# A change to a kernel

A Trainium2 kernel in raw Bass. Each change is traced through the code before it is run; then its result is given, and at the end why.

## The inputs

From the reference program:

~~~python
D_MODEL = 2048
BATCH = 1
SEQ = 256
DEPTH = 1
HEAD_DIM = 64
N_MIX_HEADS = D_MODEL // HEAD_DIM
A_HEADS = 3 * N_MIX_HEADS // 8
B_GROUPS = N_MIX_HEADS // 4
C_HEADS = N_MIX_HEADS - A_HEADS - B_GROUPS
A_WIDTH = A_HEADS * HEAD_DIM
B_WIDTH = B_GROUPS * HEAD_DIM
C_WIDTH = C_HEADS * HEAD_DIM
D_MIX = A_WIDTH + B_WIDTH + C_WIDTH
DILATED_PATTERNS = ((128, 1), (512, 4), (2048, 16))
BLOCK = 128
REL_BUCKETS = 32
REL_MAX_DISTANCE = 2048
CHUNK = 128
W_LORA = 64
A_LORA = 64
G_LORA = 256
C_LORA = W_LORA + A_LORA + G_LORA
C_IN_COLS = 3 * C_WIDTH + C_LORA
RWKV_GN_EPS = 64e-5
MEM_TOKENS = 256
MEM_HEADS = 4
MEM_HEAD_DIM = 128
MEM_INNER = MEM_HEADS * MEM_HEAD_DIM
D_FF = 5632
CONV_WIDTH = 3
IN_COLS = 3 * A_WIDTH + 2 * B_WIDTH + C_IN_COLS
NORM_EPS = 1e-6
NEG_INF = -1e30
DEPTH_2 = 2
HEAD_DIM_2 = 128
WINDOW = 128
RMS_EPS = 1e-6
NEG_INF_2 = -1e30
SWA_HEADS = 8
SWA_KV_HEADS = 2
SWA_WIDTH = SWA_HEADS * HEAD_DIM_2
SWA_KV_WIDTH = SWA_KV_HEADS * HEAD_DIM_2
def setup_inputs(seed=0):
    out = dict(first_inputs(seed))
    for name, value in second_inputs(seed + 1).items():
        if name != "x":
            out[name + "_2"] = value
    return out
def setup_inputs(seed=0):
    import zlib
    import numpy as np
    out = dict(_drawn_inputs(seed))
    spreads = {}
    factors = {'rwkv_a0': 3.366,
     'rwkv_k_k': 8.0,
     'rwkv_ln_bias': 8.0,
     'ffn_conv_b': 7.701,
     'norm_g_2': 8.0,
     'swa_sink_2': 8.0,
     'mla_q_norm_2': 8.0,
     'mla_w_uq_2': 3.237,
     'mla_kv_norm_2': 8.0,
     'diff_lambda_2': 2.766,
     'diff_subln_2': 8.0,
     'final_norm_2': 2.865}
    for name, (base, spread) in spreads.items():
        noise = np.random.default_rng([zlib.crc32(name.encode()), seed]).standard_normal(out[name].shape)
        drawn = base * np.exp(spread * noise) if base else spread * noise
        out[name] = jnp.asarray(drawn.astype(out[name].dtype))
    for name, factor in factors.items():
        out[name] = (out[name] * factor).astype(out[name].dtype)
    return out
~~~

## The kernel

This version passes the check below. Parts that the changes do not touch are left out, as marked.

~~~python
from contextlib import ExitStack
import math
import numpy as np
import concourse.bass as bass
from concourse import mybir
F32 = mybir.dt.float32
F32R = mybir.dt.float32r
I32 = mybir.dt.int32
ALU = mybir.AluOpType
ACT = mybir.ActivationFunctionType
AX = mybir.AxisListType
P = 128
S = 256
TB = S // P
D = 2048
KB = D // P
HD = 64
# ... lines 18 to 20 left out
M_H, M_D = 4, 128
# ... lines 22 to 28 left out
LAYERS = 2
# ... lines 30 to 43 left out
    def __init__(self, chain, pe="", act="", dve="", pool=""):
# ... lines 45 to 56 left out
    def __init__(self, count, name, src, groups, tok=None, ch=None, n_cols=512, units=4, kb=4,
                 wide=None):
        self.name, self.src, self.groups, self.tok, self.ch = name, src, groups, tok, ch
# ... lines 60 to 78 left out
def weave(main, fill):
    for _ in main:
        next(fill, None)
def run(part):
    for _ in part:
        pass
# ... lines 85 to 98 left out
def hybrid_two_blocks(nc, I, out):
    with ExitStack() as ctx:
# ... lines 101 to 114 left out
        ARENA = 22400
        arena = sb("arena", [P, ARENA])
# ... lines 117 to 124 left out
        PS = ctx.enter_context(nc.psum_tensor("PS", [P, 8, 512], F32))
# ... lines 126 to 137 left out
        def ar(at, *dims):
            return view(arena, at, dims)
# ... lines 140 to 146 left out
        def col(n):
            a = small_at[0]
            small_at[0] += n
            assert small_at[0] <= 512
            return small[:, a:a + n]
# ... lines 152 to 155 left out
        SQUARES = 4096
        GAINS = 20352
# ... lines 158 to 164 stand in the diff
        gains = ar(GAINS, D)
        y, y_ff = ar(0, TB, D), ar(Y_FF, TB, D)
        squares = ar(SQUARES, TB, D)
# ... lines 168 to 177 left out
        hi_made, lo_made, unit_used, act_evac, dve_evac, squared, gained = (
            new(n) for n in ("hi_made", "lo_made", "unit_used", "act_evac", "dve_evac", "squared", "gained"))
        x_squared, added, first_tap, taps, gelu_made, gated_made, ff_hi, ff_lo = (
# ... lines 181 to 193 left out
        ST_MEM_K = Stage(count, "mem_k", w_cols(I["mem_wkv"][0], 0), 1, ch=(0, 512))
# ... lines 195 to 204 left out
        ST_MEM_Q = Stage(count, "mem_q", w_cols(I["mem_wq"][0], 0), 1, ch=(0, 512))
        ST_MEM_O = Stage(count, "mem_o", lambda g, j: mem_o_rows[:, :, g * 512:(g + 1) * 512], 4, tok=(0, 512), units=1)
        ST_UP = Stage(count, "ffn_up", lambda g, j: tuple(w_up[:, 4 * j:4 * j + 4, bass.ds(g * S + a, S)]
                                                          for a in (0, D_FF)), FB // 2, ch=(0, 512), wide=0)
        ST_DOWN = Stage(count, "ffn_down", w_cols(I["ffn_w_down"][0], 0), 4, tok=(0, 512), units=FB // 4)
        ST2 = []
        for layer in range(LAYERS):
# ... lines 212 to 228 left out
            def plus(self, by, k):
                return k if self.i is None else self.i * by + k
# ... lines 231 to 236 left out
        def end_of(st):
            return Group(st, st.groups - 1)
        def load_units(sp, q, first=0, end=None):
# ... lines 240 to 272 left out
        def group_scalar(act, q, before=None, made=0):
# ... lines 274 to 284 left out
        def group_vector(dve, q, before=None, made=0, between=iter(())):
# ... lines 286 to 304 left out
        def last_vector(dve, q):
            evac_vector(dve, q)
            if q.st.vector_mid:
                q.st.vector_mid(dve, q)
            if q.st.vector_end:
                q.st.vector_end(dve, q)
        def products_scalar(act, st, before=None, made=0, more=False, opening=None, ahead=None, ends=True):
# ... lines 312 to 318 left out
        def products_vector(dve, st, before=None, made=0, more=False, opening=None, ahead=None, scale=iter(()),
                            ends=True):
# ... lines 321 to 335 left out
        def multiply(pe, q, j, row=None):
# ... lines 337 to 383 left out
        def products_tensor(pe, st, opening=None, row=None):
            if opening:
                yield from opening
            for g in range(1 if opening else 0, st.groups):
                for j in range(st.units):
                    multiply(pe, Group(st, g), j, row if g == 1 and j == 0 else None)
                    yield
# ... lines 391 to 393 left out
            def scalar(act, q):
                d = dst_a(q.g)
                act.activation(d, PS[:, 2 * q.parity, :size(d)], ACT.Copy).then_inc(act_evac, 1)
            def vector(dve, q):
                d = dst_b(q.g)
                dve.tensor_copy(d, PS[:, 2 * q.parity + 1, :size(d)]).then_inc(dve_evac, 1)
            st.scalar_evac, st.vector_evac = scalar, vector
        def scaled_evac(st, dst_a, dst_b, scale):
            def scalar(act, q):
                d = dst_a(q.g)
                act.wait_ge(scale.pool, scale["rstd"])
                act.activation(d, PS[:, 2 * q.parity, :size(d)], ACT.Copy, scale=scale.rstd[:, 0:1]).then_inc(act_evac, 1)
            def vector(dve, q):
                d = dst_b(q.g)
                dve.wait_ge(scale.pool, scale["rstd"])
                dve.tensor_scalar(d, PS[:, 2 * q.parity + 1, :size(d)], scale.rstd[:, 1:2], None, ALU.mult)\
                   .then_inc(dve_evac, 1)
# ... lines 411 to 414 left out
            def scalar(act, q):
                act.activation(half(q.g, 0), blocks_in(PS[:, 2 * q.parity, :], 2), ACT.Copy).then_inc(act_evac, 1)
            def vector(dve, q):
                dve.wait_ge(scale.dve, scale["row"])
                row = scale.row.unsqueeze(1).to_broadcast([P, 2, S])
                dve.tensor_tensor(half(q.g, 1), blocks_in(PS[:, 2 * q.parity + 1, :], 2), row, ALU.mult)
                dve.wait_ge(act_evac, q.number(1))
                dve.tensor_tensor(half(q.g, 0), half(q.g, 0), row, ALU.mult).then_inc(dve_evac, 1)
            st.scalar_evac, st.vector_evac = scalar, vector
        def scaled_to_tokens(st, dst, col0, scale):
            scaled_evac(st, lambda g: dst[:, 0, bass.ds(g * 512 + col0, 512)],
                        lambda g: dst[:, 1, bass.ds(g * 512 + col0, 512)], scale)
        def to_tokens(st, dst, col0):
            plain_evac(st, lambda g: dst[:, 0, bass.ds(g * 512 + col0, 512)],
                       lambda g: dst[:, 1, bass.ds(g * 512 + col0, 512)])
        def wide_sums(q, half, c0=0, n=4):
            return PS[:, q.bank + c0:q.bank + c0 + n, half * S:(half + 1) * S]
        def blocks_in(ap, n):
            return ap.rearrange("p (c n) -> p c n", c=n)
# ... lines 434 to 437 left out
            def scalar(act, q):
                act.activation(blocks_in(dst(q.g), n), wide_sums(q, 0, 0, n), ACT.Copy).then_inc(act_evac, 1)
# ... lines 440 to 449 left out
            def scalar(act, q):
                act.activation(blocks_in(dst(q.g), n), wide_sums(q, 0, 0, n), ACT.Copy).then_inc(act_evac, 1)
            def vector(dve, q):
                d = blocks_in(dst(q.g), n)
                dve.wait_ge(act_evac, q.number(1))
                dve.tensor_tensor(d, d, wide_sums(q, 1, 0, n), ALU.add).then_inc(dve_evac, 1)
            st.scalar_evac, st.vector_evac = scalar, vector
        def to_channels(st, at, blk0):
            if st.wide is not None:
                wide_evac(st, lambda g: arena[:, bass.ds(g * 1024 + (at + blk0 * S), 2 * st.ch[1])])
                return
            plain_evac(st, lambda g: arena[:, bass.ds(g * 1024 + (at + blk0 * S), 512)],
                       lambda g: arena[:, bass.ds(g * 1024 + (at + blk0 * S + 512), 512)])
# ... lines 463 to 469 left out
        ST_BC.scalar_evac, ST_BC.vector_evac = bc_scalar, bc_vector
# ... lines 471 to 480 left out
        ST_VB.scalar_evac, ST_VB.vector_evac = vb_scalar, vb_vector
# ... lines 482 to 490 left out
            def scalar(act, q):
                bank = PS[:, 2 * q.parity, :]
                act.activation(chunk(squares, 0, q.g), bank, ACT.Square, accum_out=ssq4[:, 0, bass.ds(q.g, 1)])
                act.activation(chunk(cat, 0, q.g), bank, ACT.Copy).then_inc(act_evac, 1)
            def vector(dve, q):
                bank = PS[:, 2 * q.parity + 1, :]
                dve.tensor_tensor(chunk(y, 1, q.g), bank, ga(q.g), ALU.mult)
                dve.tensor_copy(chunk(cat, 1, q.g), bank).then_inc(dve_evac, 1)
            def scalar_end(act, q):
                act.wait_ge(dve_evac, q.number(1))
                act.activation(chunk(squares, 1, q.g), chunk(cat, 1, q.g), ACT.Square,
                               accum_out=ssq4[:, 1, bass.ds(q.g, 1)]).then_inc(squared, 1)
            def vector_end(dve, q):
                dve.wait_ge(act_evac, q.number(1))
                dve.tensor_tensor(chunk(y, 0, q.g), chunk(cat, 0, q.g), ga(q.g), ALU.mult).then_inc(gained, 1)
# ... lines 506 to 512 left out
            def scalar(act, q):
                bank = PS[:, 2 * q.parity, :]
                act.activation(chunk(0, q.g), bank, ACT.Copy)
                act.activation(ar(FF_JUNK, 512), bank, ACT.Square, accum_out=ssq4[:, 0, bass.ds(q.g, 1)])\
                   .then_inc(act_evac, 1)
            def vector(dve, q):
                dve.tensor_copy(chunk(1, q.g), PS[:, 2 * q.parity + 1, :]).then_inc(dve_evac, 1)
            def scalar_end(act, q):
                act.wait_ge(dve_evac, q.number(1))
                act.activation(ar(FF_JUNK + 512, 512), chunk(1, q.g), ACT.Square,
                               accum_out=ssq4[:, 1, bass.ds(q.g, 1)]).then_inc(squared, 1)
            def vector_end(dve, q):
                dve.wait_ge(act_evac, q.number(1))
                dve.tensor_tensor(chunk(0, q.g), chunk(0, q.g), ga(q.g), ALU.mult)
                dve.wait_ge(squared, sums0 + q.c + 1)
                dve.tensor_tensor(chunk(1, q.g), chunk(1, q.g), ga(q.g), ALU.mult).then_inc(gained, 1)
            st.scalar_evac, st.vector_evac, st.scalar_end, st.vector_end = scalar, vector, scalar_end, vector_end
        ssq4 = [col(TB * 4).rearrange("p (t g) -> p t g", t=TB) for _ in range(3)]
# ... lines 531 to 535 left out
        norm_chain, turn_chain = Chain(new, "norm"), Chain(new, "turn")
        CHUNKS = (slice(0, 512), slice(512, 1024), slice(1024, 2048))
        def norm_job():
            j = Steps(norm_chain, act="sq0 a0 a1 a2", dve="sq1 mean b0 b1 b2", pool="rstd")
            j.ssq, j.rstd = col(2), col(2)
            return j
        def add_job():
            j = Steps(norm_chain, dve="sum mean x00 x01 x10 x11", pool="rstd")
            j.rstd = col(2)
            return j
        def added_norm_job(add):
            j = Steps(norm_chain, act="sq a0 a1 a2", dve="sum mean b0 b1 b2", pool="rstd")
            j.add, j.ssq, j.rstd = add, col(2 * TB), col(2)
            return j
        def summed_norm_job(steps=dict(act="a0 a1 a2", dve="sum mean b0 b1 b2", pool="rstd")):
            j = Steps(norm_chain, **steps)
            j.add, j.ssq, j.rstd = None, col(TB * 4), col(2)
            return j
# ... lines 554 to 573 left out
        def changed_vector(dve, j, src, scaled):
            yield
            if j.add:
                dve.wait_ge(j.act, j["sq"])
# ... lines 578 to 583 left out
        def quarters_add_job():
# ... lines 585 to 593 stand in the diff
                j.row, j.tile = ar(row_at, S), ar(tile_at, TB, P)
# ... lines 595 to 597 left out
        def quarters_ready(add):
            def ready(pe, k):
                if k % 4 == 0:
                    pe.wait_ge(add.dve, add[f"x{k // 4}"])
            return ready
        def quarters_vector(dve, j, y=y):
# ... lines 604 to 619 left out
        def mean_vector(dve, j, ssq):
            dve.tensor_reduce(j.rstd, ssq, AX.X, ALU.add).then_inc(j.dve, 1)
            dve.wait_ge(j.dve, j["sum"])
            dve.tensor_scalar(j.rstd, j.rstd, 1.0 / D, EPS, ALU.mult, ALU.add).then_inc(j.dve, 1)
# ... lines 624 to 635 left out
        def scale_vector(dve, j):
            if j.add:
                dve.wait_ge(j.act, j["sq"])
            mean_vector(dve, j, j.ssq.rearrange("p (t g) -> p t g", t=TB))
            yield
            yield from scale_row_vector(dve, j, ROW_BANK)
# ... lines 642 to 664 left out
        def rows_gpsimd(pool, j):
            pool.wait_ge(j.dve, j["mean"])
            power_minus_half(pool, j.rstd, 2).then_inc(j.pool, 1)
        def turn_job(n_blocks=KB, single=True):
            pairs = range(n_blocks // 2)
            per = [f"{2 * n + i}" for n in pairs for i in range(2)] if single else [f"{n}" for n in pairs]
            j = Steps(turn_chain, pe=" ".join(f"t{n}" for n in pairs), act=" ".join(f"hi{n}" for n in per),
                      dve=" ".join(f"lo{n}" for n in per))
            j.n_blocks, j.single, j.end = n_blocks, single, j.dve1
            return j
        def turn_bank(n):
            return 4 + n % 4
        def turn_pair_tensor(pe, j, n, block, ready=None):
# ... lines 678 to 708 left out
        def opening_tensor(pe, st, j, block, ready=None):
# ... lines 710 to 718 left out
        def opening_scalar(act, st, j, gain=None, rows=iter(()), made=1):
# ... lines 720 to 731 left out
        def opening_vector(dve, st, j, gain=None, rows=iter(()), made=1):
# ... lines 733 to 744 left out
        def unscaled_opening_scalar(act, st, j, gain, squares=iter(()), made=1):
# ... lines 746 to 762 left out
        def unscaled_opening_vector(dve, st, j, gain, quarters=iter(()), made=1):
# ... lines 764 to 778 left out
        def rows_ready(nj):
            def ready(pe, k):
                if k in (0, 4, 8):
                    pe.wait_ge(nj.act, nj[f"a{k // 4}"])
                    pe.wait_ge(nj.dve, nj[f"b{k // 4}"])
            return ready
        def blocks_of(rows):
            return lambda t, k: rows[:, t, k * P:(k + 1) * P]
        def gain_of(name):
            return lambda k: par(name, k)
        def add_vector(dve, j, ssq, y=y):
# ... lines 790 to 803 left out
        def prepare_tensor(pe):
# ... lines 805 to 865 left out
        def gating_tensor(pe):
# ... lines 867 to 925 left out
                dve.tensor_reduce(st["mean"][:, t_:t_ + 1], z_b[:, t_, B_W:], AX.X, ALU.add).then_inc(sgu.dve, 1)
            dve.wait_ge(sgu.dve, sgu["mean1"])
            dve.tensor_scalar(st["mean"], st["mean"], 1.0 / B_W, None, ALU.mult).then_inc(sgu.dve, 1)
# ... lines 929 to 931 left out
                dve.tensor_scalar(z_b[:, t_, B_W:], z_b[:, t_, B_W:], st["mean"][:, t_:t_ + 1], None, ALU.subtract)\
# ... lines 933 to 1009 left out
        zeros = [Steps(lane["chain"], pool="state products") for lane in rk_lanes]
# ... lines 1011 to 1018 left out
            j = Steps(lane["chain"],
                      pe="low lora nsum nbc bonus0 bonus pair0 pair1 pair2 pair3 bt mt "
                         + " ".join((f"xt{l} " if l > 1 else "") + f"m{l} n{l}" for l in range(1, 7))
                         + " s0r s0m state s1r s1m out" + (" fgate" if inside else ""),
                      act="sig_e sig_a sq nb end f0 f1 g0 g1 h0 h1 hh btc " + " ".join(f"xc{l}" for l in range(2, 7))
                          + " r0 st0 st1 r1 y0 y1" + (" fsq" if inside else ""),
# ... lines 1025 to 1333 left out
        def finish_vector(dve, j, made, bank, mean, var, sq, vb_, at0=0, gates_made=None):
# ... lines 1335 to 1394 left out
            j = Steps(head_lanes[n % 2]["chain"], pe="scores turned mixed", act="exp0 exp1 copied",
                      dve="max0 max1 neg recip put0 put1")
            j.kind, j.h, j.lane = "head", n, head_lanes[n % 2]
            side_jobs.append(j)
        a_norm = Steps(head_lanes[1]["chain"], act="sq", pool="rstd", dve="sq1 mean x0 x1")
        a_norm.kind, a_norm.lane, a_norm.ssq, a_norm.rstd = "norm", head_lanes[1], col(2), col(2)
# ... lines 1401 to 1403 left out
            j = Steps(lane["chain"], pe="fgate", act="fsq", dve=FIN_DVE, pool=FIN_POOL)
# ... lines 1405 to 1547 left out
        def heads(lanes, n, name, pairs, scale, v, put, put_steps, bias=None, sink=None, put_act=""):
# ... lines 1549 to 1566 left out
                    j = Steps(lane["chain"], pe=job["pe"], act=job["act"], dve=job["dve"])
# ... lines 1568 to 1602 left out
        def head_scalar(act, j):
            job, bank, s_, p_ = j.job, j.lane["bank"], j.lane["s"], j.lane["p"]
            nm, den = j.lane["nm"], j.lane["den"]
            src = s_ if job["bias"] else PS[:, bank, :]
            yield
# ... lines 1608 to 1615 stand in the diff
            yield
            act.wait_ge(j.pe, j["turned"])
            act.activation(s_, PS[:, bank, :], ACT.Copy).then_inc(j.act, 1)
# ... lines 1619 to 1622 left out
        def head_vector(dve, j):
            job, bank, s_ = j.job, j.lane["bank"], j.lane["s"]
            nm, den = j.lane["nm"], j.lane["den"]
# ... lines 1626 to 1634 left out
            dve.tensor_reduce(nm, src.rearrange("p (t k) -> p t k", t=TB), AX.X, ALU.max).then_inc(j.dve, 1)
            dve.wait_ge(j.dve, j["max"])
            if job["sink"] is not None:
                dve.tensor_scalar(nm, nm, job["scale"], job["sink"], ALU.mult, ALU.max).then_inc(j.dve, 1)
# ... lines 1639 to 1649 stand in the diff
                dve.wait_ge(j.act, j["expsink"])
                dve.tensor_tensor(den, den, j.lane["ex"], ALU.add).then_inc(j.dve, 1)
                dve.wait_ge(j.dve, j["den"])
            else:
                dve.wait_ge(j.act, j["exp1"])
            dve.reciprocal(den, den).then_inc(j.dve, 1)
# ... lines 1656 to 1661 left out
        def lane_jobs(part, e, made):
            for j in made:
# ... lines 1664 to 1676 stand in the diff
        def mem_starts(pe):
            pe.wait_ge(act_evac, ST_MEM_Q.G1)
            pe.wait_ge(dve_evac, ST_MEM_Q.G1)
# ... lines 1680 to 1684 left out
        def channel(name, g, half, c, k=0):
            at_ = PARAM_AT[name] + (k * 2 + half) * FB + c
            return params[:, bass.ds(g * 2 + at_, 1)]
        def up_scalar(act, q):
# ... lines 1689 to 1703 stand in the diff
                half, c = m // 2, m % 2
                last = act.activation(conv[:, q.parity, m, :], rows_up[:, q.parity, m, :], ACT.Identity,
                                      scale=channel("conv_w", q.g, half, c, 2), bias=channel("conv_b", q.g, half, c))
            last.then_inc(first_tap, 1)
        def conv_vector(dve, q):
            dve.wait_ge(first_tap, q.plus(2, q.c + 1))
            for back in (1, 2):
                if back == 2:
                    dve.wait_ge(taps, q.plus(4, 2 * q.c + 1))
# ... lines 1713 to 1722 left out
        def gate_vector(dve, q):
            dve.wait_ge(gelu_made, q.plus(2, q.c + 1))
            dve.tensor_tensor(act_ff[:, bass.ds(q.g * (2 * S), 2 * S)],
                              conv[:, q.parity, 0:2, :].rearrange("p c n -> p (c n)"),
                              conv[:, q.parity, 2:4, :].rearrange("p c n -> p (c n)"), ALU.mult).then_inc(gated_made, 1)
        ST_UP.scalar_evac, ST_UP.vector_evac = up_scalar, up_vector
        ST_UP.scalar_mid, ST_UP.vector_mid = conv_scalar, conv_vector
        ST_UP.scalar_end, ST_UP.vector_end = gate_scalar, gate_vector
        UP_TURNS = (ST_UP.groups - 2) // 2
        def up_sync(sp):
            load_units(sp, Group(ST_UP, 0))
            with sp.Fori(0, UP_TURNS) as i:
# ... lines 1735 to 1750 stand in the diff
            run(group_scalar(act, Group(ST_UP, 1), before=Group(ST_UP, 0)))
            run(group_scalar(act, Group(ST_UP, 2), before=Group(ST_UP, 1)))
            with act.Fori(0, UP_TURNS - 1) as i:
# ... lines 1754 to 1763 stand in the diff
                run(group_vector(dve, Group(ST_UP, 4, i), before=Group(ST_UP, 3, i)))
            run(group_vector(dve, end_of(ST_UP), before=Group(ST_UP, ST_UP.groups - 2)))
# ... lines 1766 to 1794 left out
        def down_first_vector(dve):
            before = end_of(ST_UP)
            for j in range(ST_DOWN.units):
# ... lines 1798 to 1805 left out
                elif j == 3:
# ... lines 1807 to 1812 stand in the diff
        SINK, LAM, SUBLN, TRIG, INV, POS = 21504, 21512, 21768, 21896, 22024, 22056
# ... lines 1814 to 1817 left out
        AV, AG, CQ, CKV, KR, BG, CV, CG = 0, 256, 1280, 1664, 1920, 1984, 2496, 3008
# ... lines 1819 to 1888 left out
        def places_gpsimd(pool):
            pool.wait_ge(pos_in, 64)
# ... lines 1891 to 1901 stand in the diff
            xs = x[:, 1, bass.ds(q.g * 512, 512)]
            dve.tensor_tensor(xs, xs, PS[:, 2 * q.parity + 1, :], ALU.add).then_inc(dve_evac, 1)
        def out2_vector_end(dve, q):
            dve.wait_ge(act_evac, q.number(1))
            xs = x[:, 0, bass.ds(q.g * 512, 512)]
            dve.tensor_tensor(xs, xs, y2[:, bass.ds(q.g * 512, 512)], ALU.add).then_inc(gained, 1)
        def squares_of(layer):
            def scalar_end(act, q):
                ssq = rows_norm[layer].ssq
                if layer or q.c:
                    act.wait_ge(x_squared, 4 * layer + q.c)
                for t in (1, 0):
                    if t:
                        act.wait_ge(dve_evac, q.number(1))
                    else:
                        act.wait_ge(gained, 12 + 4 * layer + q.c + 1)
                    last = act.activation(ar(X_JUNK + 512 * t, 512), x[:, t, bass.ds(q.g * 512, 512)], ACT.Square,
                                          accum_out=ssq[:, 4 * t + q.g:4 * t + q.g + 1])
                last.then_inc(x_squared, 1)
            return scalar_end
# ... lines 1922 to 1934 stand in the diff
        qr, rot = ar(QR, TB, 5, 64), ar(ROT, TB, 6, 64)
        RANKS = ((CQ, 3, "q_norm", cq_t), (CKV, 2, "kv_norm", ckv_t))
        L2 = []
        for layer in range(LAYERS):
# ... lines 1939 to 2225 left out
        def mixed_block(t_, k):
            return (ztok[:, t_, AG + k * P:AG + (k + 1) * P] if k < 8 else
                    ztok[:, t_, BG + (k - 8) * P:BG + (k - 7) * P] if k < 12 else
                    diff_out[:, t_, (k - 12) * P:(k - 11) * P])
# ... lines 2230 to 2249 stand in the diff
        def mixer_gain(k):
            return par("attn_gain", k) if k < 6 else par("sgu_gain", k - 6) if k < 10 else 1.0
        def mixer_made(e):
            for lane in rk_lanes + head_lanes:
                e.wait_ge(lane["chain"].dve, lane["chain"].n[2])
        def recurrence_made(e):
            for late in LATE:
                e.wait_ge(late.j.act, late.j["y1"])
            for lane in head_lanes:
                e.wait_ge(lane["chain"].dve, lane["chain"].n[2])
# ... lines 2260 to 2325 left out
        def mixer(e, recur, side):
            run(together(*[one_by_one([recur(e, rk_jobs[b]) for b in (i, i + 3)]) for i in range(3)],
# ... lines 2328 to 2338 stand in the diff
        def diff_rows(dve, layer):
            d, ssq = L2[layer]["diff"], L2[layer]["ssq"]
# ... lines 2341 to 2351 left out
        def _(pe):
# ... lines 2353 to 2366 left out
            fill = prepare_tensor(pe)
            weave(products_tensor(pe, ST_B1), fill)
            fill = together(fill, gating_tensor(pe))
            weave(products_tensor(pe, ST_QK), fill)
            weave(products_tensor(pe, ST_V0), fill)
# ... lines 2372 to 2390 stand in the diff
                weave(products_tensor(pe, st["c_qk"]), fill)
                weave(products_tensor(pe, st["c_vg"]), fill)
# ... lines 2393 to 2400 left out
        def _(act):
# ... lines 2402 to 2421 left out
            rows = rows_scalar(act, n_x, x, cat)
# ... lines 2423 to 2432 left out
            fill = prepare_scalar(act)
            weave(products_scalar(act, ST_B1, before=end_of(ST_VB), more=True), fill)
            fill = together(fill, gating_scalar(act))
            weave(products_scalar(act, ST_QK, before=end_of(ST_B1), more=True), fill)
            weave(products_scalar(act, ST_V0, before=end_of(ST_QK)), fill)
# ... lines 2438 to 2465 stand in the diff
                act.dma_start(w_uq, I["mla_w_uq_2"][layer].rearrange("(k p) n -> p k n", p=P)).then_inc(small_in, 16)
# ... lines 2467 to 2473 left out
                fill = together(gates_scalar(act, layer), ranks_scalar(act, layer))
# ... lines 2475 to 2477 left out
                act.wait_ge(act_evac, st["c_vg"].G1)
                act.wait_ge(dve_evac, st["c_vg"].G1)
                gate = ztok[:, :, CG:CG + 512]
                act.activation(gate, gate, ACT.Silu).then_inc(L2[layer]["diff"].act, 1)
                on_all_lanes(act, lane_scalar, lanes2[layer])
# ... lines 2483 to 2489 stand in the diff
            act.wait_ge(out_done, 64)
        @block.vector
        def _(dve):
            dve.memset(minus_half, -0.5).then_inc(bias_job.dve, 1)
            dve.memset(arena[REL:REL + 1, TBL:TBL + A_H], 1.0).then_inc(bias_job.dve, 1)
            dve.wait_ge(bias_job.pe, bias_job["rows"])
            dve.tensor_copy(arena[0:A_H, WROW:WROW + 384], PS[0:A_H, 7, 0:384]).then_inc(bias_job.dve, 1)
            dve.wait_ge(mem_in, 16)
            rows = rows_vector(dve, n_mem, ar(0, TB, D), cat)
# ... lines 2499 to 2501 left out
            run(products_vector(dve, ST_MEM_K, more=True,
                                opening=opening_vector(dve, ST_MEM_K, t_mem, gain_of("g_src"), rows)))
            dve.wait_ge(x_in, 16)
            dve.wait_ge(t_mem.pe, t_mem.pe1)
            rows = rows_vector(dve, n_x, x, cat)
# ... lines 2507 to 2512 left out
            fill = prepare_vector(dve)
            weave(products_vector(dve, ST_B1, before=end_of(ST_VB), more=True), fill)
            fill = together(fill, gating_vector(dve))
# ... lines 2516 to 2521 left out
            run(products_vector(dve, ST_OUT,
                                opening=gains_then(dve, out_opening_vector(dve)),
# ... lines 2524 to 2537 stand in the diff
                turn_pair_vector(dve, t_o, n)
            dve.wait_ge(gains_in, 32)
# ... lines 2540 to 2565 stand in the diff
                run(products_vector(dve, st["tok_end"], before=end_of(st["tok"]), more=True))
                fill = together(gates_vector(dve, layer), ranks_vector(dve, layer))
# ... lines 2568 to 2571 left out
                ssq = L2[layer]["ssq"]
                for j in lanes_end(lanes2[layer]):
                    dve.wait_ge(j.act, j.act1)
                dve.tensor_scalar(ssq, ssq, 1.0 / P, EPS, ALU.mult, ALU.add).then_inc(d.dve, 1)
                lanes_made(dve, lanes2[layer])
# ... lines 2577 to 2583 stand in the diff
            dve.wait_ge(final.pool, final["rstd"])
            for t, h in HALVES:
# ... lines 2586 to 2589 left out
        def _(pool):
# ... lines 2591 to 2603 left out
            add_gpsimd(pool, add_mem)
            rows_gpsimd(pool, n_ffn)
# ... lines 2606 to 2614 stand in the diff
                for t_ in range(TB):
                    gate = ztok[:, t_, CG:CG + 512].rearrange("p (h n) -> p h n", h=4)
                    pool.tensor_tensor(gate, gate, subln.unsqueeze(1).to_broadcast([P, 4, P]), ALU.mult)\
                        .then_inc(d.pool, 1)
                pool.wait_ge(d.dve, d["mean"])
                power_minus_half(pool, L2[layer]["ssq"], TB * 4).then_inc(d.pool, 1)
            pool.wait_ge(final.dve, final["mean"])
            power_minus_half(pool, final.rstd, 2).then_inc(final.pool, 1)
        @block.sync
        def _(sp):
# ... lines 2625 to 2650 left out
            sp.dma_start(gains, bcast("sandwich_gains", D, D)).then_inc(gains_in, 16)
# ... lines 2652 to 2662 stand in the diff
                for name in ("q", "kv", "tok", "tok_end", "c_qk", "c_vg", "out"):
# ... lines 2664 to 2666 left out
            for h in range(2):
                sp.wait_ge(final.dve, final[f"out1{h}"])
                sp.dma_start(half_row(out_rows, 1, h), half_row(cat, 1, h)).then_inc(out_done, 16)
# ... lines 2670 to 2728 left out
~~~

## The check

Each version is built for the chip and then run in the instruction-level simulator with its race detector on. The run must end, and the outputs must be finite and agree with the reference within bounds. A version can fail by a data race, a semaphore race, a deadlock, NaN or inf, wrong values, a read of memory that it has not written, or a refusal by the build. The simulator fills memory that was never written with NaN and refuses most reads of bytes that still belong to an earlier tile. The race detector takes semaphore waits and drains, with what follows from them, as order. Queue order serves between TensorE's matmuls and transposes, except in the row-tile case below; on another engine it does not order a compute instruction's write after an earlier compute instruction's read, whatever the distance. It also counts as data races, when nothing orders them, two engines on one PSUM bank and 32-partition quadrant, reads included; two matmuls from different row tiles of one tiling mode into one bank and quadrant; and two Pool instructions in which different Q7 cores both read or both write the same 16 partitions, the cores being counted from each operand's start partition. A wait on an engine's compute instruction covers its earlier compute instructions. Most reads of SBUF or PSUM bytes last written under another tensor's name are refused, padding included.

## Change 1, to the kernel above

~~~diff
--- before.py
+++ after.py
@@ -158,7 +158,6 @@
         TBL, ONEHOT, WROW = 21248, 21264, 21648
         SW, SBIAS = 21248, 22272
         CONV, UP_ROWS = 16128, 18176
-        FF_ROW, FF_TILE = 15360, 15616
         FF_JUNK, Y_FF = 14336, 16128
         X_JUNK = 12032
         cat = ar(CAT, TB, D)
@@ -585,9 +584,9 @@
             j = Steps(norm_chain, dve="sum mean x0 x1 x2 x3", pool="rstd")
             j.rstd = col(2)
             return j
-        def scale_job(add=None, row_at=None, tile_at=None, dve="sum mean"):
+        def scale_job(add=None, row_at=None, tile_at=None, dve="sum mean", chain=norm_chain):
             row = row_at is not None
-            j = Steps(norm_chain, pe="turned" if row else "", act="sq" if add else "",
+            j = Steps(chain, pe="turned" if row else "", act="sq" if add else "",
                       dve=dve + (" tile row" if row else ""), pool="rstd")
             j.add, j.ssq, j.rstd = add, col(TB * 4), col(2)
             if row:
@@ -1608,8 +1607,7 @@
             act.wait_ge(j.dve, j["neg1"] if job["sink"] is not None else j["neg"])
             for t_ in range(TB):
                 act.activation(p_[:, t_ * S:(t_ + 1) * S], src[:, t_ * S:(t_ + 1) * S], ACT.Exp, bias=nm[:, t_:t_ + 1],
-                               scale=mem_pos[:, t_:t_ + 1] if job["name"] == "mem" else job["scale"],
-                               accum_out=den[:, t_:t_ + 1]).then_inc(j.act, 1)
+                               scale=job["scale"], accum_out=den[:, t_:t_ + 1]).then_inc(j.act, 1)
             if job["sink"] is not None:
                 act.activation(j.lane["ex"], nm, ACT.Exp, bias=job["sink"]).then_inc(j.act, 1)
             yield
@@ -1639,11 +1637,7 @@
                 dve.wait_ge(j.dve, j["neg"])
                 dve.tensor_scalar(nm, nm, -1.0, None, ALU.mult).then_inc(j.dve, 1)
             else:
-                if job["name"] == "mem":
-                    dve.wait_ge(n_memq.dve, n_memq["neg"])
-                    dve.tensor_tensor(nm, nm, mem_neg, ALU.mult).then_inc(j.dve, 1)
-                else:
-                    dve.tensor_scalar(nm, nm, -job["scale"], None, ALU.mult).then_inc(j.dve, 1)
+                dve.tensor_scalar(nm, nm, -job["scale"], None, ALU.mult).then_inc(j.dve, 1)
             yield
             yield
             if job["sink"] is not None:
@@ -1664,13 +1658,6 @@
                 yield from part(e, j)
         def plain_put(h):
             return "put0 put1"
-        mem_pos, mem_neg = col(2), col(2)
-        def mem_scale_vector(dve):
-            dve.wait_ge(n_memq.act, n_memq["sq"])
-            mean_vector(dve, n_memq, n_memq.ssq.rearrange("p (t g) -> p t g", t=TB))
-            dve.wait_ge(n_memq.pool, n_memq["rstd"])
-            dve.tensor_scalar(mem_pos, n_memq.rstd, M_D ** -0.5, None, ALU.mult).then_inc(n_memq.dve, 1)
-            dve.tensor_scalar(mem_neg, n_memq.rstd, -(M_D ** -0.5), None, ALU.mult).then_inc(n_memq.dve, 1)
         def put_mem(dve, j, t_, ps, rden):
             h = j.job["h"]
             dve.tensor_scalar(o_mem[:, t_, h * P:(h + 1) * P], ps, rden, None, ALU.mult).then_inc(j.dve, 1)
@@ -1689,15 +1676,10 @@
             if q.c >= 2:
                 act.wait_ge(gated_made, q.plus(2, q.c - 1))
             act.activation(rows_up[:, q.parity, :, :], wide_sums(q, 0), ACT.Copy).then_inc(act_evac, 1)
-        up_scale = []
         def up_vector(dve, q):
-            scale, = up_scale
             dve.wait_ge(act_evac, q.number(1))
             up = rows_up[:, q.parity, :, :]
-            dve.tensor_tensor(up, up, wide_sums(q, 1), ALU.add).then_inc(added, 1)
-            dve.wait_ge(scale.dve, scale["row"])
-            dve.wait_ge(added, q.plus(2, q.c + 1))
-            dve.tensor_tensor(up, up, scale.row.unsqueeze(1).to_broadcast([P, 4, S]), ALU.mult).then_inc(dve_evac, 1)
+            dve.tensor_tensor(up, up, wide_sums(q, 1), ALU.add).then_inc(dve_evac, 1)
         def conv_scalar(act, q):
             act.wait_ge(dve_evac, q.number(1))
             for m in range(4):
@@ -1735,16 +1717,14 @@
                 load_units(sp, Group(ST_UP, 1, i))
                 load_units(sp, Group(ST_UP, 2, i))
             load_units(sp, end_of(ST_UP))
-        def up_tensor(pe, opening, row):
-            def group(q, row=None):
+        def up_tensor(pe, opening):
+            def group(q):
                 for j in range(4):
-                    multiply(pe, q, j, None if j else row)
+                    multiply(pe, q, j)
             run(opening)
-            group(Group(ST_UP, 1), row)
-            group(Group(ST_UP, 2))
-            with pe.Fori(0, UP_TURNS - 1) as i:
-                group(Group(ST_UP, 3, i))
-                group(Group(ST_UP, 4, i))
+            with pe.Fori(0, UP_TURNS) as i:
+                group(Group(ST_UP, 1, i))
+                group(Group(ST_UP, 2, i))
             group(end_of(ST_UP))
         def up_scalar_program(act, opening):
             run(opening)
@@ -1754,10 +1734,9 @@
                 run(group_scalar(act, Group(ST_UP, 3, i), before=Group(ST_UP, 2, i)))
                 run(group_scalar(act, Group(ST_UP, 4, i), before=Group(ST_UP, 3, i)))
             run(group_scalar(act, end_of(ST_UP), before=Group(ST_UP, ST_UP.groups - 2)))
-        def up_vector_program(dve, opening, scale):
+        def up_vector_program(dve, opening):
             run(opening)
-            next(scale)
-            run(group_vector(dve, Group(ST_UP, 1), before=Group(ST_UP, 0), between=scale))
+            run(group_vector(dve, Group(ST_UP, 1), before=Group(ST_UP, 0)))
             run(group_vector(dve, Group(ST_UP, 2), before=Group(ST_UP, 1)))
             with dve.Fori(0, UP_TURNS - 1) as i:
                 run(group_vector(dve, Group(ST_UP, 3, i), before=Group(ST_UP, 2, i)))
@@ -1807,6 +1786,7 @@
                     gate_vector(dve, before)
                 yield
         ZT, ZTOK = 0, 4608
+        L2_ROW, L2_TILE = 11648, 15808
         NT_COLS = 3520
         zt2, ztok = ar(ZT, 18, S), ar(ZTOK, TB, NT_COLS)
         W_UQ, W_UKV, DIST, DISTM = 16128, 18432, 20480, 20992
@@ -1891,11 +1871,18 @@
             for t_ in range(TB):
                 pool.tensor_tensor(d_i[:, t_ * S:(t_ + 1) * S], pos_i[:, 0:S], pos_i[:, S + t_:S + t_ + 1].to_broadcast([P, S]),
                                    ALU.subtract).then_inc(places.pool, 1)
-        def kv_scalar(act, q):
-            act.activation(ar(ZT + 8 * S, 512), PS[:, 2 * q.parity, :], ACT.Copy).then_inc(act_evac, 1)
-        def kv_vector(dve, q):
-            dve.tensor_copy(ztok[:, :, AV:AV + 256], PS[:, 2 * q.parity + 1, :].rearrange("p (t n) -> p t n", t=TB))\
-               .then_inc(dve_evac, 1)
+        def kv_evac(st, scale):
+            def scalar(act, q):
+                act.wait_ge(scale.pool, scale["rstd"])
+                for t in range(TB):
+                    last = act.activation(ztok[:, t, AV:AV + 256], PS[:, 2 * q.parity + 1, t * 256:(t + 1) * 256], ACT.Copy,
+                                          scale=scale.rstd[:, t:t + 1])
+                last.then_inc(act_evac, 1)
+            def vector(dve, q):
+                dve.wait_ge(scale.dve, scale["row"])
+                dve.tensor_tensor(ar(ZT + 8 * S, 2, S), blocks_in(PS[:, 2 * q.parity, :], 2),
+                                  scale.row.unsqueeze(1).to_broadcast([P, 2, S]), ALU.mult).then_inc(dve_evac, 1)
+            st.scalar_evac, st.vector_evac = scalar, vector
         def out2_scalar(act, q):
             act.activation(y2[:, bass.ds(q.g * 512, 512)], PS[:, 2 * q.parity, :], ACT.Copy).then_inc(act_evac, 1)
         def out2_vector(dve, q):
@@ -1922,13 +1909,15 @@
         rows_norm = []
         for layer, st in enumerate(ST2):
             st["out"].scalar_end = squares_of(layer)
-            to_channels(st["q"], ZT, 0)
-            st["kv"].scalar_evac, st["kv"].vector_evac = kv_scalar, kv_vector
-            to_tokens(st["tok"], ztok, AG)
-            plain_evac(st["tok_end"], lambda g: ztok[:, 0, AG + 2048:AG + 2240], lambda g: ztok[:, 1, AG + 2048:AG + 2240])
-            to_channels(st["c_qk"], ZT, 10)
-            to_tokens(st["c_vg"], ztok, CV)
             st["out"].scalar_evac, st["out"].vector_evac, st["out"].vector_end = out2_scalar, out2_vector, out2_vector_end
+        def evacuations(st, scale):
+            scaled_wide_evac(st["q"], lambda g: arena[:, bass.ds(g * 1024 + ZT, 1024)], scale)
+            kv_evac(st["kv"], scale)
+            scaled_to_tokens(st["tok"], ztok, AG, scale)
+            scaled_evac(st["tok_end"], lambda g: ztok[:, 0, AG + 2048:AG + 2240],
+                        lambda g: ztok[:, 1, AG + 2048:AG + 2240], scale)
+            scaled_to_channels(st["c_qk"], ZT, 10, scale)
+            scaled_to_tokens(st["c_vg"], ztok, CV, scale)
         gate_chain, rank_chain, diff_chain = Chain(new, "gates"), Chain(new, "ranks"), Chain(new, "subln")
         lam, subln = ar(LAM, 4, 64), ar(SUBLN, P)
         cq_t, ckv_t = ar(CQT, 3, S), ar(CKVT, 2, S)
@@ -2230,20 +2219,20 @@
         n_mem, t_mem = norm_job(), turn_job()
         n_x, t_x = norm_job(), turn_job()
         t_out = turn_job()
-        add_out = quarters_add_job()
-        n_memq, t_memq = scale_job(add_out, dve="sum mean pos neg"), turn_job()
+        add_out = add_job()
+        n_memq, t_memq = added_norm_job(add_out), turn_job()
         t_o = turn_job(M_H, single=False)
-        add_mem = quarters_add_job()
-        n_ffn, t_ffn = scale_job(add_mem, FF_ROW, FF_TILE), turn_job()
-        up_scale.append(n_ffn)
-        add_ffn = add_job()
+        add_mem = add_job()
+        n_ffn, t_ffn = added_norm_job(add_mem), turn_job()
+        add_ffn = quarters_add_job()
         n_l, t_l, t_mixed = [], [], []
         for layer in range(LAYERS):
-            n_l.append(added_norm_job(add_ffn) if layer == 0 else rows_norm[layer - 1])
+            n_l.append(scale_job(add_ffn, L2_ROW, L2_TILE) if layer == 0 else rows_norm[layer - 1])
             t_l.append(turn_job())
             t_mixed.append(turn_job(single=False))
-            rows_norm.append(summed_norm_job() if layer < LAYERS - 1 else
+            rows_norm.append(scale_job(None, L2_ROW, L2_TILE) if layer < LAYERS - 1 else
                              summed_norm_job(dict(dve="sum mean out00 out01 out10 out11", pool="rstd")))
+            evacuations(ST2[layer], n_l[layer])
         final = rows_norm[-1]
         final_gain = ar(W_UQ, D)
         out_rows = out[0].rearrange("(t p) d -> p t d", p=P)
@@ -2328,11 +2317,26 @@
                          *[one_by_one([side(e, j) for j in jobs]) for jobs in LANE_JOBS]))
         def on_all_lanes(e, part, made):
             run(together(*[lane_jobs(part, e, m) for m in made]))
+        def outputs_ready(layer):
+            def ready(pe, k):
+                if k % 4 == 0:
+                    pe.wait_ge(gained, 12 + 4 * (layer - 1) + k // 4 + 1)
+            return ready
+        def end_scalar(act, q):
+            q.st.scalar_end(act, q)
+            yield
+        def end_vector(dve, q):
+            q.st.vector_end(dve, q)
+            yield
         def next_q(layer):
             return ST2[layer + 1]["q"] if layer + 1 < LAYERS else None
         def some(part, n):
             for _ in range(n):
                 next(part)
+        def layer_scale(dve, layer):
+            if layer:
+                dve.wait_ge(x_squared, 4 * layer)
+            yield from scale_vector(dve, n_l[layer])
         def gains_then(dve, opening):
             yield from opening
             dve.wait_ge(gains_in, 16)
@@ -2372,19 +2376,20 @@
             run(fill)
             mixer(pe, recur_tensor, side_tensor)
             run(products_tensor(pe, ST_OUT, out_opening_tensor(pe)))
-            run(products_tensor(pe, ST_MEM_Q, opening_tensor(pe, ST_MEM_Q, t_memq, blocks_of(x), quarters_ready(add_out))))
+            run(products_tensor(pe, ST_MEM_Q, opening_tensor(pe, ST_MEM_Q, t_memq, blocks_of(cat), rows_ready(n_memq))))
             on_all_lanes(pe, lane_tensor, mem_lanes)
             lanes_made(pe, mem_lanes)
             for n in range(2):
                 turn_pair_tensor(pe, t_o, n, blocks_of(o_mem))
             pe.wait_ge(t_o.dve, t_o.end)
             run(products_tensor(pe, ST_MEM_O))
-            up_tensor(pe, opening_tensor(pe, ST_UP, t_ffn, blocks_of(x), quarters_ready(add_mem)), n_ffn)
+            up_tensor(pe, opening_tensor(pe, ST_UP, t_ffn, blocks_of(cat), rows_ready(n_ffn)))
             run(products_tensor(pe, ST_DOWN, down_first_tensor(pe)))
             for layer in range(LAYERS):
                 st = ST2[layer]
-                run(products_tensor(pe, st["q"],
-                                    opening_tensor(pe, st["q"], t_l[layer], blocks_of(cat), rows_ready(n_l[layer]))))
+                ready = outputs_ready(layer) if layer else quarters_ready(add_ffn)
+                run(products_tensor(pe, st["q"], opening_tensor(pe, st["q"], t_l[layer], blocks_of(x), ready),
+                                    n_l[layer]))
                 for name in ("kv", "tok", "tok_end"):
                     run(products_tensor(pe, st[name]))
                 fill = ranks_tensor(pe, layer)
@@ -2438,28 +2443,30 @@
             run(fill)
             mixer(act, recur_scalar, side_scalar)
             run(products_scalar(act, ST_OUT, opening=out_opening_scalar(act), ahead=ST_MEM_Q))
-            run(products_scalar(act, ST_MEM_Q, opening=unscaled_opening_scalar(act, ST_MEM_Q, t_memq, gain_of("g_mem"),
-                                                                               squares_scalar(act, n_memq))))
+            rows = changed_scalar(act, n_memq, x, cat)
+            some(rows, 4)
+            run(products_scalar(act, ST_MEM_Q, opening=opening_scalar(act, ST_MEM_Q, t_memq, gain_of("g_mem"), rows)))
             on_all_lanes(act, lane_scalar, mem_lanes)
             lanes_made(act, mem_lanes)
             split_hi(act, Group(ST_MEM_O, 0), 0)
             for n in range(2):
                 turn_pair_scalar(act, t_o, n)
             run(products_scalar(act, ST_MEM_O, made=1, ahead=ST_UP))
-            up_scalar_program(act, unscaled_opening_scalar(act, ST_UP, t_ffn, gain_of("g_ffn"), squares_scalar(act, n_ffn)))
+            rows = changed_scalar(act, n_ffn, x, cat)
+            some(rows, 4)
+            up_scalar_program(act, opening_scalar(act, ST_UP, t_ffn, gain_of("g_ffn"), rows))
             run(products_scalar(act, ST_DOWN, opening=down_first_scalar(act), ahead=ST2[0]["q"]))
             for layer in range(LAYERS):
                 st = ST2[layer]
-                rows = changed_scalar(act, n_l[layer], x, cat)
-                next(rows)
+                squares = end_scalar(act, end_of(ST2[layer - 1]["out"])) if layer else squares_scalar(act, n_l[layer])
                 if layer == 0:
+                    act.wait_ge(add_ffn.dve, add_ffn["sum"])
                     act.dma_start(pos_i[:, 0:S], bcast("positions_2", 0, S)).then_inc(pos_in, 16)
                     for t_ in range(TB):
                         act.dma_start(pos_i[:, S + t_:S + t_ + 1], bass.AP(I["positions_2"].tensor, t_ * P, [[1, P], [1, 1]]))\
                            .then_inc(pos_in, 16)
                     act.dma_start(ar(INV, L2_HALF), bcast("inv_freq", 0, L2_HALF)).then_inc(pos_in, 16)
-                some(rows, 3)
-                opening = opening_scalar(act, st["q"], t_l[layer], gain_of(f"g_l{layer}"), rows)
+                opening = unscaled_opening_scalar(act, st["q"], t_l[layer], gain_of(f"g_l{layer}"), squares)
                 fill = places_scalar(act) if layer == 0 else iter(())
                 weave(products_scalar(act, st["q"], more=True, opening=opening), fill)
                 run(fill)
@@ -2483,7 +2490,7 @@
                 lanes_made(act, lanes2[layer])
                 split_hi(act, Group(st["out"], 0), 0)
                 run(products_scalar(act, st["out"], opening=opening_scalar(act, st["out"], t_mixed[layer]),
-                                    ahead=next_q(layer)))
+                                    ahead=next_q(layer), ends=layer == LAYERS - 1))
             for h in range(2):
                 act.wait_ge(final.dve, final[f"out0{h}"])
                 act.dma_start(half_row(out_rows, 0, h), half_row(cat, 0, h)).then_inc(out_done, 16)
@@ -2524,14 +2531,10 @@
                                 ahead=ST_MEM_Q))
             dve.wait_ge(squared, 4)
             dve.wait_ge(gained, 4)
-            mean_vector(dve, add_out, ssq4[0])
-            dve.wait_ge(add_out.pool, add_out["rstd"])
-            quarters = quarters_vector(dve, add_out)
-            some(quarters, 2)
-            run(products_vector(dve, ST_MEM_Q, more=True,
-                                opening=unscaled_opening_vector(dve, ST_MEM_Q, t_memq, gain_of("g_mem"), quarters)))
-            mem_scale_vector(dve)
-            last_vector(dve, end_of(ST_MEM_Q))
+            add_vector(dve, add_out, ssq4[0])
+            rows = changed_vector(dve, n_memq, x, cat)
+            some(rows, 4)
+            run(products_vector(dve, ST_MEM_Q, opening=opening_vector(dve, ST_MEM_Q, t_memq, gain_of("g_mem"), rows)))
             on_all_lanes(dve, lane_vector, mem_lanes)
             split_lo(dve, Group(ST_MEM_O, 0), 0)
             for n in range(2):
@@ -2540,26 +2543,24 @@
             run(products_vector(dve, ST_MEM_O, made=1, ahead=ST_UP))
             dve.wait_ge(squared, 8)
             dve.wait_ge(gained, 8)
-            mean_vector(dve, add_mem, ssq4[1])
-            dve.wait_ge(add_mem.pool, add_mem["rstd"])
-            quarters = quarters_vector(dve, add_mem)
-            some(quarters, 2)
-            up_vector_program(dve, unscaled_opening_vector(dve, ST_UP, t_ffn, gain_of("g_ffn"), quarters),
-                              scale_vector(dve, n_ffn))
+            add_vector(dve, add_mem, ssq4[1])
+            rows = changed_vector(dve, n_ffn, x, cat)
+            some(rows, 4)
+            up_vector_program(dve, opening_vector(dve, ST_UP, t_ffn, gain_of("g_ffn"), rows))
             dve.wait_ge(gains_in, 48)
             run(products_vector(dve, ST_DOWN, opening=down_first_vector(dve), ahead=ST2[0]["q"]))
             dve.wait_ge(squared, 12)
             dve.wait_ge(gained, 12)
-            add_vector(dve, add_ffn, ssq4[2], y_ff)
+            mean_vector(dve, add_ffn, ssq4[2])
+            dve.wait_ge(add_ffn.pool, add_ffn["rstd"])
             for layer in range(LAYERS):
                 st, d = ST2[layer], L2[layer]["diff"]
-                if layer:
-                    dve.wait_ge(x_squared, 4 * layer)
-                rows = changed_vector(dve, n_l[layer], x, cat)
-                some(rows, 4)
-                opening = opening_vector(dve, st["q"], t_l[layer], gain_of(f"g_l{layer}"), rows)
+                quarters = end_vector(dve, end_of(ST2[layer - 1]["out"])) if layer else quarters_vector(dve, add_ffn, y_ff)
+                if layer == 0:
+                    some(quarters, 2)
+                opening = unscaled_opening_vector(dve, st["q"], t_l[layer], gain_of(f"g_l{layer}"), quarters)
                 fill = places_vector(dve) if layer == 0 else iter(())
-                weave(products_vector(dve, st["q"], more=True, opening=opening), fill)
+                weave(products_vector(dve, st["q"], more=True, opening=opening, scale=layer_scale(dve, layer)), fill)
                 run(fill)
                 run(products_vector(dve, st["kv"], before=end_of(st["q"]), more=True))
                 run(products_vector(dve, st["tok"], before=end_of(st["kv"]), more=True))
@@ -2577,7 +2578,7 @@
                 split_lo(dve, Group(st["out"], 0), 0)
                 run(products_vector(dve, st["out"],
                                     opening=opening_vector(dve, st["out"], t_mixed[layer], rows=diff_rows(dve, layer)),
-                                    ahead=next_q(layer)))
+                                    ahead=next_q(layer), ends=layer == LAYERS - 1))
             dve.wait_ge(x_squared, 4 * LAYERS)
             sums_vector(dve, final)
             dve.wait_ge(final_in, 16)
@@ -2606,9 +2607,9 @@
             add_gpsimd(pool, add_ffn)
             for layer in range(LAYERS):
                 d, g = L2[layer]["diff"], L2[layer]["gates"]
-                rows_gpsimd(pool, n_l[layer])
                 if layer == 0:
                     places_gpsimd(pool)
+                rows_gpsimd(pool, n_l[layer])
                 ranks_gpsimd(pool, layer)
                 pool.wait_ge(d.act, d["silu"])
                 pool.wait_ge(g.dve, g["subln"])
@@ -2652,11 +2653,11 @@
             for g in range(1, ST_OUT.groups):
                 load_units(sp, Group(ST_OUT, g))
             products_sync(sp, ST_MEM_Q)
-            sp.wait_ge(add_out.dve, add_out["x3"])
+            sp.wait_ge(add_out.dve, add_out["x11"])
             sp.dma_start(gains, bcast("sandwich_gains", 3 * D, D)).then_inc(gains_in, 16)
             products_sync(sp, ST_MEM_O)
             up_sync(sp)
-            sp.wait_ge(add_mem.dve, add_mem["x3"])
+            sp.wait_ge(add_mem.dve, add_mem["x11"])
             sp.dma_start(gains, bcast("sandwich_gains", 5 * D, D)).then_inc(gains_in, 16)
             products_sync(sp, ST_DOWN)
             for layer in range(LAYERS):
~~~

### Trace

1. Hunks in order.
 - FF_ROW and FF_TILE go; `scale_job` gains `chain=norm_chain`.
 - `head_scalar` and `head_vector` use `job["scale"]` for mem; `mem_pos`, `mem_neg` and `mem_scale_vector` go.
 - `up_vector` becomes one add into `rows_up`, incrementing `dve_evac`.
 - `up_tensor` loops groups 1 and 2 over UP_TURNS; the row argument goes. `up_vector_program` loses its scale.
 - L2_ROW 11648 and L2_TILE 15808 appear. `kv_evac` swaps which engine reads which PSUM bank and scales.
 - `evacuations` makes layer outputs scaled. The jobs of memq, ffn, `add_ffn` and the layers change type.
 - `outputs_ready`, `end_scalar`, `end_vector` and `layer_scale` are new. PE, ACT and DVE programs follow, with `ends=layer == LAYERS - 1` on out.
 - Pool runs `places_gpsimd` before `rows_gpsimd`; SP waits move from x3 to x11.

2. Are columns, names and steps sound? `col` loses `mem_pos` and `mem_neg` (4). memq and ffn ssq go 8 to 4 each, and layer 0 goes 4 to 8, so use shrinks. `rows_norm[0]` stays at 8. `add_job` declares x11, which SP now awaits. `scale_job(..., L2_ROW, L2_TILE)` declares turned, tile and row. L2_ROW is assigned before the calls, and `norm_chain` stands before the default is evaluated. Jobs are made in the order add_out, n_memq, add_mem, n_ffn, add_ffn, n_l0, rows_norm0, final, which is also the order in which the engines use them.

3. Do the new row and tile bytes collide? `ztok` is 4608 + 2*3520 = 11648, so it ends where L2_ROW begins. The row takes 11648..11904 and X_JUNK begins at 12032. L2_TILE takes 15808..16064, below W_UQ and Y_FF at 16128 and above FF_JUNK's end, 15360. `act_ff` is 44*256 = 11264 columns; its base is not printed. QR, ROT and y2 bases are also left out, so no collision is shown.

4. Up stage. Groups are 5632/256 = 22, so UP_TURNS = 10. PE: group 0 in the opening, then i=0 gives 1 and 2, i=5 gives 11 and 12, i=9 gives 19 and 20, and `end_of` is 21. That is 22 groups, matching `up_sync`. `multiply`'s waits are left out. `up_vector` waits `act_evac` at `q.number(1)` before reading `rows_up`, and now increments `dve_evac` once per group, as before. `conv_scalar` waits for that, so it still reads complete rows. The removed `added` increments have no printed reader left. The rstd scale is now in the rows, since `changed_*` writes `cat` and the opening reads `blocks_of(cat)` behind a0..a2 and b0..b2.

5. Mem heads. The query rows are normalised in `cat` before the product, so only the constant scale remains. nm times `-job["scale"]` is one increment; the old branch also incremented once, so "neg" keeps its count. The value passed for mem is left out.

6. kv banks. Does each engine still read the data meant for its target? Before, ACT took bank 2p into ZT+8S and DVE took bank 2p+1 into AV. Now DVE takes 2p into ZT+8S and ACT takes 2p+1 into AV with slices t*256. Content follows the bank. The engines touch different banks, so there is no collision. Reuse of the banks depends on PE waiting for both semaphores; the lines of `multiply` are left out. ACT's PSUM input with a [P,1] scale is legal, and DVE has only one PSUM input.

7. Deadlock between row and evacuation? DVE's q evacuation waits for "row". The row needs PE "turned", issued at g==1, j==0, after group 0. In `scale_vector` the mean comes first, then a yield, then tile and row. Pool supplies rstd after "mean". Pool now runs places first: it waits `pos_in` 64. ACT issues 4 DMAs (1 + 2 + 1) after waiting for `add_ffn["sum"]`, which DVE produces in `mean_vector` before the q opening. The rest of `places_gpsimd` is the two-trip subtract with no wait on DVE. No cycle forms.

8. Do positions and distances overwrite live bytes? POS, INV and DIST lie in `gains`, 20352..22400. The last reads of `gains` are in the down ends. DVE waits squared 12 and gained 12 before "sum", and ACT waits for "sum", so the DMAs follow every gains read. Pool writes `d_i` after `pos_in`. `y_ff` ends at 16128 + 4096 = 20224, below DIST at 20480.

9. y_ff is now read during the q opening. The w_uq load at 16128 is issued by ACT after the q stage. ACT's evacuations follow the opening, which needs PE transposes behind x3 through `quarters_ready`, and x3 follows the y_ff reads. This is ordered.

10. Layer 1 opening with `ends` false. `end_vector` waits `act_evac` and raises gained to 12+4 = 16. PE at k=0,4,8,12 waits 13,14,15,16. For chunk 3, `out2_vector` on DVE precedes the increment, so x at t=1 is covered too. `end_scalar` waits x_squared 3, `dve_evac` and gained 16, then makes x_squared 4. `layer_scale` waits for 4 before the mean. If the opening advances a one-yield generator by plain `next`, a second call would fail; that line is left out. Both engines' last out evacuations precede their first turned copies, so the PE wait on those copies also orders reuse of banks 0 and 1.

11. Does the squares scratch meet ztok? The scratch of `squares_scalar` is left out; if it is SQUARES, 4096..8192, it overlaps ztok. ACT's ztok writes follow its wait on `scale["rstd"]` in `kv_evac`, and DVE's ztok writes follow its wait on "sq" in `scale_vector`.

12. Weighing. No printed line shows a fault. The riskiest new accesses are PE's reads of x in layer 1, closed by `pe.wait_ge(gained, 12 + 4 * (layer - 1) + k // 4 + 1)`, and the swapped kv banks, whose reuse waits are left out. The forecast is that the version passes, with the hidden openings and `multiply` as the remaining doubt.

Verdict before the run: it passes the check (chance of passing: 77 in 100).

### Result

The version passed the check. It also gave the right result on a Trainium2 chip.

## Why change 1 passed

A near version failed with a data race:

~~~text
RaceCondition: Single-core race (core 0)
READ(arena) without proper synchronization with prior op WRITE(arena) that updates pos_in to 16, but this READ only waited on pos_in >= 0. The prior op is SDMA packets on HWDGE queue of Activation (qActDynamicHW) engines 0,1,2,3,4,5,6,7,8,9,10,11,12,13,14,15 (#11 on engine 0).
Prior Instruction I-12264 : ACT DMACopy out=[dt.int32@arena_set+22056:[[22400, 128], [1, 256]]] in=[dt.int32@in_positions_2_set:[[0, 128], [1, 256]]] queue=qActDynamicHW mode=Copy oob_is_err=True cce_op=AluOpType.bypass single_packet=False ant_dge_precooked=True  update:S[pos_in]+=16
[cut]
~~~

From that version to this one:

~~~diff
--- before.py
+++ after.py
@@ -585,7 +585,7 @@
             j.rstd = col(2)
             return j
-        def scale_job(add=None, row_at=None, tile_at=None, dve="sum mean"):
+        def scale_job(add=None, row_at=None, tile_at=None, dve="sum mean", chain=norm_chain):
             row = row_at is not None
-            j = Steps(norm_chain, pe="turned" if row else "", act="sq" if add else "",
+            j = Steps(chain, pe="turned" if row else "", act="sq" if add else "",
                       dve=dve + (" tile row" if row else ""), pool="rstd")
             j.add, j.ssq, j.rstd = add, col(TB * 4), col(2)
@@ -2461,4 +2461,5 @@
                 squares = end_scalar(act, end_of(ST2[layer - 1]["out"])) if layer else squares_scalar(act, n_l[layer])
                 if layer == 0:
+                    act.wait_ge(add_ffn.dve, add_ffn["sum"])
                     act.dma_start(pos_i[:, 0:S], bcast("positions_2", 0, S)).then_inc(pos_in, 16)
                     for t_ in range(TB):
@@ -2607,7 +2608,7 @@
             for layer in range(LAYERS):
                 d, g = L2[layer]["diff"], L2[layer]["gates"]
-                rows_gpsimd(pool, n_l[layer])
                 if layer == 0:
                     places_gpsimd(pool)
+                rows_gpsimd(pool, n_l[layer])
                 ranks_gpsimd(pool, layer)
                 pool.wait_ge(d.act, d["silu"])
~~~

The easiest break was the bytes shared by `gains` and the layer constants. `gains = ar(GAINS, D)` covers 20352 to 22400, and POS is 22056, so the `positions_2` load writes inside it. The DOWN stage multiplies by `ga(q.g)` from there.

The change removes `next(rows)`, which stood before these loads in the passing kernel; its body is left out, but it likely held the protecting wait. The new `act.wait_ge(add_ffn.dve, add_ffn["sum"])` replaces it. "sum" is raised by the reduce in `mean_vector`, which DVE issues after `dve.wait_ge(squared, 12)` and `dve.wait_ge(gained, 12)`. A wait on an engine's compute instruction covers its earlier compute instructions, so every DVE read of `gains` precedes the load.

The near version lacks that wait. Its message names the Activation-queue DMA of 256 int32 at 22056 and a READ that waited only on `pos_in >= 0`. The reader is not named; it is likely a DVE multiply by `ga(q.g)` in a DOWN end. The deciding rule, that an unordered write and read of the same bytes race, comes from the check and the message. How the missing wait behaves on a chip was not run.

The trace in hindsight. The forecast was right. Step 8 decided it: it placed POS in 20352..22400 and tied the DMAs to "sum" behind squared 12 and gained 12, the order the near version lacked. Recounted: 22 up groups with 10 turns, 4 DMAs making 64, row 11648..11904, tile 15808..16064, gained 13 to 16. Steps 4 and 6 rested on the left-out `multiply`, step 9 on `quarters_vector`, step 10 on the openings, and step 11 guessed the scratch. The simulator pass and the right chip result settle those doubts for this version. Step 12 ranked two other accesses as riskiest and left out the `gains` overlap.

To carry over. When a change removes a generator step that stood before a DMA into reused arena bytes, find the wait that went with it and check that a new wait orders the load after the last reads of the old tenant.
